# A change to a kernel

A Trainium2 kernel in raw Bass. Each change is traced through the code before it is run; then its result is given, and at the end why.

## The inputs

From the reference program:

~~~python
D_MODEL = 2048
BATCH = 1
SEQ = 512
DEPTH = 1
DEC_BATCH = 8
DEC_SEQ = 1
PAST_LEN = 2048
PAGE_SIZE = 128
HEAD_DIM = 128
N_HEADS = D_MODEL // HEAD_DIM
N_KV_HEADS = 4
KV_GROUP = N_HEADS // N_KV_HEADS
ATT_WIDTH = N_HEADS * HEAD_DIM
KV_WIDTH = N_KV_HEADS * HEAD_DIM
IDX_HEADS = 16
IDX_DIM = 128
IDX_SCALE = (IDX_HEADS * IDX_DIM) ** -0.5
TOPK_MAX = 256
Q_BLOCK = 128
POOL_WINDOWS = (2, 4, 8, 16)
POOL_GROUPS = 4
POOL_WIDTH = D_MODEL // 2
POOL_GROUP_DIM = POOL_WIDTH // POOL_GROUPS
POOL_STATE = max(POOL_WINDOWS) - 1
ROPE_THETA = 10000.0
EPS = 1e-6
IN_SIZES = (ATT_WIDTH, KV_WIDTH, KV_WIDTH, IDX_HEADS * IDX_DIM, IDX_DIM, IDX_HEADS,
            ATT_WIDTH, POOL_WIDTH, POOL_WIDTH, D_MODEL, D_MODEL)
IN_WIDTH = sum(IN_SIZES)
kernel_name = 'dsa_pool_gated_hybrid_step'
_drawn_inputs = setup_inputs
def setup_inputs(seed: int = 0) -> dict:
    key = jax.random.key(seed)
    ks = jax.random.split(key, 20)
    f = jnp.float32
    n_pages = PAST_LEN // PAGE_SIZE
    n_used = DEC_BATCH * n_pages
    n_pool = n_used + max(n_used // 4, 1)
    def nrm(k, shape, s):
        return jax.random.normal(k, shape, f) * s
    page_table = jax.random.permutation(ks[8], n_pool)[:n_used].reshape(DEC_BATCH, n_pages).astype(jnp.int32)
    return {
        'x_prompt': nrm(ks[0], (BATCH, SEQ, D_MODEL), 1.0),
        'x_sample': nrm(ks[1], (DEC_BATCH, DEC_SEQ, D_MODEL), 1.0),
        'c_prompt': nrm(ks[2], (BATCH, D_MODEL), 1.0),
        'c_sample': nrm(ks[3], (DEC_BATCH, D_MODEL), 1.0),
        'cache_k': nrm(ks[4], (DEPTH, n_pool, PAGE_SIZE, N_KV_HEADS, HEAD_DIM), 1.0),
        'cache_v': nrm(ks[5], (DEPTH, n_pool, PAGE_SIZE, N_KV_HEADS, HEAD_DIM), 1.0),
        'cache_kidx': nrm(ks[6], (DEPTH, n_pool, PAGE_SIZE, IDX_DIM), 1.0),
        'state_pool': nrm(ks[7], (DEPTH, DEC_BATCH, POOL_STATE, POOL_WIDTH), 1.0),
        'page_table': page_table,
        'g_norm': 1.0 + nrm(ks[9], (DEPTH, D_MODEL), 0.01),
        'w_ada': nrm(ks[10], (DEPTH, D_MODEL, 3 * D_MODEL), 0.5 * D_MODEL ** -0.5),
        'b_ada': nrm(ks[11], (DEPTH, 3 * D_MODEL), 0.01),
        'w_in': nrm(ks[12], (DEPTH, D_MODEL, IN_WIDTH), D_MODEL ** -0.5),
        'w_pool': nrm(ks[13], (DEPTH, POOL_GROUPS, POOL_GROUP_DIM, POOL_GROUP_DIM), POOL_GROUP_DIM ** -0.5),
        's_pool': 1.0 + nrm(ks[14], (DEPTH, POOL_WIDTH), 0.1),
        'w_a_proj': nrm(ks[15], (DEPTH, ATT_WIDTH, D_MODEL), ATT_WIDTH ** -0.5),
        'w_b_proj': nrm(ks[16], (DEPTH, POOL_WIDTH, D_MODEL), POOL_WIDTH ** -0.5),
        'w_out': nrm(ks[17], (DEPTH, D_MODEL, D_MODEL), D_MODEL ** -0.5),
        'g_final': 1.0 + nrm(ks[18], (D_MODEL,), 0.01),
    }
def setup_inputs(seed=0):
    import zlib
    import numpy as np
    out = dict(_drawn_inputs(seed))
    spreads = {}
    factors = {'g_norm': 5.916, 'b_ada': 4.969, 'g_final': 5.658}
    for name, (base, spread) in spreads.items():
        noise = np.random.default_rng([zlib.crc32(name.encode()), seed]).standard_normal(out[name].shape)
        drawn = base * np.exp(spread * noise) if base else spread * noise
        out[name] = __import__('jax').numpy.asarray(drawn.astype(out[name].dtype))
    for name, factor in factors.items():
        out[name] = (out[name] * factor).astype(out[name].dtype)
    return out
~~~

## The kernel

This version passes the check below. Parts that the changes do not touch are left out, as marked.

~~~python
from contextlib import ExitStack
import numpy as np
import concourse.bass as bass
import concourse.mybir as mybir
F32 = mybir.dt.float32
F32R = mybir.dt.float32r
BF16 = mybir.dt.bfloat16
U32 = mybir.dt.uint32
I32 = mybir.dt.int32
ALU = mybir.AluOpType
ACT = mybir.ActivationFunctionType
AX = mybir.AxisListType
P = 128
D = 2048
KT = D // P
SEQ = 512
NB = 8
TOK = SEQ + NB
HALF = TOK // 2
HEADS = 16
KVH = 4
# ... lines 22 to 28 left out
EPS = 1e-6
ATT_SCALE = P ** -0.5
IDX_SCALE = (HEADS * P) ** -0.5
MASKED = -1e30
TAKEN = -3e38
C_Q, C_K, C_V, C_QI, C_KI, C_WI = 0, 2048, 2560, 3072, 5120, 5248
C_GA, C_U, C_GB, C_MA, C_MB = 5264, 7312, 8336, 9360, 11408
CHUNKS = 4 * NB
# ... lines 37 to 43 stand in the diff
RING_SEM = [RING_AT[u] % STAGES for u in range(ADA_UNITS)]
RING_USE = [RING_SEM[:u].count(RING_SEM[u]) for u in range(ADA_UNITS)]
STAGE_ADA = [RING_SEM.count(i) for i in range(STAGES)]
Q_A, Q_B, Q_C, Q_D, Q_E, Q_F1, Q_F2, Q_G, Q_END = 0, 9, 13, 29, 37, 53, 61, 69, 77
N_A, N_B, N_C, N_D, N_E, N_F1, N_F2, N_G = 0, 9, 11, 27, 35, 51, 59, 67
OFF = [0, 128, 384, 768, 1280]
S_AT = [(0, 0), (1, 0), (0, 128), (2, 0)]
PT_AT = {(qb, kb): sum(4 - k for k in range(kb)) + qb - kb for kb in range(4) for qb in range(kb, 4)}
# ... lines 52 to 60 left out
    at = 0
    def enter(self, i, first, per):
        self.base += self.k
        self.at = self.base + (i - first) * per
# ... lines 65 to 68 left out
        self.at, self.k = self.base, 0
ROW_GROUPS = (slice(0, 5, 4), slice(1, 2, 1), slice(2, 3, 1), slice(3, 4, 1))
def build(nc, t, out):
# ... lines 72 to 78 left out
    def at(name, off, shape, dt=F32):
        size = int(np.prod(shape[1:])) * (2 if dt == BF16 else 4)
        assert off + size <= 229368 - BASE, (name, off, size)
        return nc.alloc_sbuf_tensor_at(name, shape, dt, offset=BASE + off)
    act_hi = at("act_hi", 0, [P, KT, TOK], F32R)
    act_lo = at("act_lo", 33280, [P, KT, TOK], F32R)
# ... lines 85 to 89 left out
    ident = at("ident", A0, [P, P])
    misc = at("misc", A0 + 768, [P, 512])
    qSm = at("qSm", A0 + 2816, [P, 528])
    sgaS = at("sgaS", A0 + 5376, [P, HEADS, NB])
    attS = at("attS", A0 + 5888, [P, HEADS, NB])
    A1 = A0 + 6400
    xs = at("xs", A1, [NB, D])
    scoreS = at("scoreS", A1, [NB, PAST + 8])
    ys = at("ys", A1, [NB, D])
    A2 = A1 + 8256
# ... lines 100 to 106 stand in the diff
    wiW = at("wiW", A2 + 2048, [P, KT, 32])
    mA = at("mA", TAIL, [P, KT, 9])
    mB = at("mB", TAIL + 576, [P, KT, 9])
    tri = at("tri", TAIL + 1152, [P, P])
    rows_cs = at("rows_cs", TAIL + 1664, [P, P])
    rows_cp = at("rows_cp", TAIL + 2176, [16, P])
    rows_b = at("rows_b", TAIL + 2688, [48, P])
    rows_gs = at("rows_gs", TAIL + 3200, [24, P])
    A3 = A2 + 128
    cosT = at("cosT", A3 + 8192, [P, TOK])
    sinT = at("sinT", A3 + 10272, [P, TOK])
    kiT = at("kiT", A3 + 12352, [P, TOK])
    accS = at("accS", A3 + 14432, [P, 1280])
    reluP = at("reluP", A3 + 19552, [P, 1280])
    qiT = [at(f"qiT{p}", A3 + 24672 + 2080 * p, [P, TOK]) for p in range(2)]
    swp = at("swp", A3 + 28832, [P, TOK])
    ebuf = at("ebuf", A3 + 30912, [P, TOK])
    wiT = at("wiT", A3 + 32992, [HEADS, TOK])
    kT = at("kT", A2, [P, KVH, TOK])
# ... lines 126 to 130 left out
    silu_ga = at("silu_ga", BG, [P, HEADS, TOK])
    ktok = at("ktok", A3 + 52224, [P, 4, 512])
    stok = at("stok", A3 + 60416, [NB, 2, 512])
    vT = [at(f"vT{p}", A3 + 64512 + 2080 * p, [P, TOK]) for p in range(2)]
# ... lines 135 to 137 left out
    qiS = at("qiS", A3 + 71232, [P, 288])
    eye8 = at("eye8", A3 + 72384, [HEADS, P])
# ... lines 140 to 148 left out
    pool_hi = at("pool_hi", A2, [P, 8, TOK], F32R)
    pool_lo = at("pool_lo", A2 + 16640, [P, 8, TOK], F32R)
    big1 = at("big1", A2, [P, KT, TOK])
    big2 = at("big2", A2 + 33280, [P, KT, TOK])
    Z0 = A2 + 33280
# ... lines 154 to 158 left out
    pooled = at("pooled", Z0 + 21760, [P, 2, TOK])
# ... lines 160 to 162 left out
    Z = A2 + 66560
    e_back = at("e_back", Z, [P, TOK])
    s_back = at("s_back", Z + 2080, [P, TOK])
# ... lines 166 to 170 left out
    ksel = [at("ksel0", Z + 5216, [P, 2, 512]), at("ksel1", A2 + 12 * 2080, [P, 2, 512])]
    vsel = [at("vsel0", Z + 9312, [P, 2, 512]), at("vsel1", A2 + 14 * 2080, [P, 2, 512])]
    rowf = at("rowf", A1, [NB, 6, 256])
    kselT = at("kselT", A1, [P, KVH, 256])
    pS = at("pS", A1 + 4096, [P, 256])
    pST = at("pST", A1 + 5120, [P, 64])
    oS = at("oS", A1 + 5376, [P, P])
    att_stage = [at(f"att_stage{s}", Z + 5216 + 2048 * s if s < 4 else A1 + 2048 * (s - 4), [P, SEQ])
# ... lines 179 to 181 left out
    gate_unit = [at("gate_unit0", Z + 5216, [P, 2048]), at("gate_unit1", A1, [P, 2048])]
    gate_row = at("gate_row", TAIL + 1664, [NB + 1, 512])
    yrow = at("yrow", A2, [P, 4, D])
    sm = at("sm", Z, [P, KT, 32])
    gate_p = at("gate_p", A2 + 33280, [P, D])
    gate_s = at("gate_s", A2 + 41472, [NB, D])
    gfin = at("gfin", A2 + 49664, [P, D])
    xch = at("xch", A2 + 57856, [P, 4, 512])
# ... lines 190 to 211 left out
    qiS_rows = qiS[:].rearrange("p (r x) -> p r x", x=144)[:, :, 0:P].rearrange("p r (j c) -> p r j c", c=32)
    vS = misc[:, 480:512].rearrange("p (k b) -> p k b", b=NB)
    acc = [ctx.enter_context(nc.psum_tensor(f"acc{p}", [P, 2, 512], F32)) for p in range(2)]
    ps = ctx.enter_context(nc.psum_tensor("ps", [P, 4, 512], F32))
# ... lines 216 to 218 left out
    att_dram = nc.dram_tensor("att_dram", (HEADS, P, SEQ), F32).ap()
# ... lines 220 to 224 left out
    unit_done = [sem(f"unit_done{p}") for p in range(2)]
    acc_free = [sem(f"acc_free{p}") for p in range(2)]
    S = sem
    ksel_new, ksel_landed = ([sem(f"ksel_{n}{p}") for p in range(2)] for n in ("new", "landed"))
    vsel_new, vsel_landed = ([sem(f"vsel_{n}{p}") for p in range(2)] for n in ("new", "landed"))
    w_in, w_ada, w_a, w_b, w_out = (t[n][0] for n in ("w_in", "w_ada", "w_a_proj", "w_b_proj", "w_out"))
    def cols(w, c):
        return w[:, bass.ds(c, P)].rearrange("(k p) n -> p k n", p=P)
    def quarter(w, kq, c):
        return w[kq * 512:(kq + 1) * 512, bass.ds(c, 512)].rearrange("(k p) n -> p k n", p=P)
    def wi_rows(j):
        return acc[1][32 * j:32 * j + HEADS, :, 0:HALF]
# ... lines 237 to 240 left out
    def _(sp):
        def load(q, p, src, first=False):
            if not first:
                sp.wait_ge(lo_ready[p], q - 1 + p)
            k, n = src.shape[1], src.shape[2]
            dst = raw[p][:, 0:k * n].rearrange("p (k n) -> p k n", n=n)
            sp.dma_start(dst, src).then_inc(raw_landed[p], 16)
        def load_ada(u):
# ... lines 249 to 258 stand in the diff
                load(Q_A + 1, 0, cols(w_in, C_QI), first=True)
            if u == LATE + 2:
                sp.wait_ge(S("ring_done"), RING_LAST[1] + 1)
                load(Q_A, 1, cols(w_in, C_KI), first=True)
            load_ada(u)
            if u == 0:
                sp.dma_start(xs[:], t["x_sample"].rearrange("b s d -> (b s) d")).then_inc(S("xs_landed"), 16)
# ... lines 266 to 271 left out
        sp.dma_start(wiW[:], w_in[:, C_WI:C_WI + 32].rearrange("(k p) n -> p k n", p=P)
                     ).then_inc(S("tables_landed"), 16)
        load(Q_A + 1, 1, cols(w_in, C_QI + P))
        sp.wait_ge(S("ring_done"), ADA_UNITS)
        sp.dma_start(cosT[:], t["k_cos"]).then_inc(S("rope_landed"), 16)
        sp.dma_start(sinT[:], t["k_sin"]).then_inc(S("rope_landed"), 16)
        with sp.Fori(1, 8) as i:
            load(Q_A + 1 + i, 0, cols(w_in, C_QI + 256 * i))
            load(Q_A + 1 + i, 1, cols(w_in, C_QI + P + 256 * i))
        for j in range(8):
            load(Q_B + j // 2, j % 2, cols(w_in, C_K + P * j))
        sp.wait_ge(S("ki_tok_ready"), 1)
        sp.dma_start(out["kidx_p"].rearrange("(t p) d -> p t d", p=P), kitok[:]).then_inc(S("out_front"), 16)
# ... lines 285 to 297 stand in the diff
        load(Q_D, 1, cols(w_in, C_U + P))
        load(Q_D + 1, 0, cols(w_in, C_GB))
        load(Q_D + 1, 1, cols(w_in, C_GB + P))
        sp.wait_ge(S("att_stored"), HEADS * 16)
        sp.wait_ge(S("front_done"), 1)
        sp.dma_start(wpool[:], t["w_pool"][0].rearrange("g (c p) d -> p g c d", p=P)).then_inc(S("pool_landed"), 16)
        sp.dma_start(state[:], t["state_pool"][0].rearrange("b s c -> (b s) c")).then_inc(S("pool_landed"), 16)
        sp.dma_start(out["pool_s"][:, 0:STATE - 1, :], t["state_pool"][0, :, 1:STATE, :]).then_inc(S("out_pool"), 16)
        for g in range(4):
            if g:
                load(Q_D + 2 * g + 1, 0, cols(w_in, C_GB + 256 * g))
                load(Q_D + 2 * g + 1, 1, cols(w_in, C_GB + 256 * g + P))
            if g < 3:
                load(Q_D + 2 * g + 2, 0, cols(w_in, C_U + 256 * g + 256))
                load(Q_D + 2 * g + 2, 1, cols(w_in, C_U + 256 * g + 256 + P))
            else:
                load(Q_E, 0, cols(w_in, C_MB))
                load(Q_E, 1, cols(w_b, 0))
# ... lines 316 to 319 left out
        with sp.Fori(Q_E + 1, Q_F1) as q:
            load(q, 0, cols(w_in, P * q + (C_MB - P * Q_E)))
            load(q, 1, cols(w_b, P * q - P * Q_E))
        load(Q_F1, 0, cols(w_in, C_MA))
        load(Q_F1, 1, cols(w_in, C_MA + P))
        with sp.Fori(1, 8) as i:
            load(Q_F1 + i, 0, cols(w_in, C_MA + 256 * i))
            load(Q_F1 + i, 1, cols(w_in, C_MA + 256 * i + P))
        load(Q_F2, 0, cols(w_a, 0))
        load(Q_F2, 1, cols(w_a, P))
# ... lines 330 to 344 left out
        for n in range(2, 2 * 8):
            load(Q_F2 + n // 2, n % 2, cols(w_a, P * n))
# ... lines 347 to 349 left out
            c, part = divmod(n - 4, 3)
            if n >= 4 and part < 2:
                load_gate_unit(4 * c + 2 * part)
                load_gate_unit(4 * c + 2 * part + 1)
            if n >= 7 and part == 0:
# ... lines 355 to 357 left out
        for kq in range(2):
            load(Q_G, kq, quarter(w_out, kq, 0))
# ... lines 360 to 363 left out
        for kq in range(2, 4):
            sp.wait_ge(S("sample_used"), kq - 1)
            load(Q_G + 1, kq - 2, quarter(w_out, kq, 0))
# ... lines 367 to 375 left out
        for c in range(1, 4):
            for kq in range(4):
                sp.wait_ge(S("sample_used"), 4 * c + kq - 1)
                load(Q_G + 2 * c + kq // 2, kq % 2, quarter(w_out, kq, 512 * c))
# ... lines 380 to 389 left out
    def _(pool):
        def low_part(p, a, b):
            return nc.gpsimd.tensor_tensor(wlo[p][:, a:b], raw[p][:, a:b], whi[p][:, a:b].bitcast(F32), ALU.subtract)
        def lo(q, p, n=2048):
            pool.wait_ge(hi_ready[p], q + p)
            for part in range(3):
                low_part(p, part * n // 4, (part + 1) * n // 4)
            low_part(p, 3 * n // 4, n).then_inc(lo_ready[p], 1)
        pool.wait_ge(S("ring_done"), RING_LAST[4] + 1)
# ... lines 399 to 408 stand in the diff
                pool.wait_ge(S("si_T"), u - 2)
# ... lines 410 to 419 stand in the diff
                gather(u)
            lo(Q_B + (j + 2) // 2, j % 2)
        gather(CHUNKS - 1)
# ... lines 423 to 432 stand in the diff
            pool.wait_ge(S("attn_pv"), h)
            value_head(h)
        lo(Q_D, 1)
        with pool.Fori(Q_D + 1, Q_E) as q:
            lo(q, 0)
            lo(q, 1)
        with pool.Fori(Q_E, Q_F1) as q:
# ... lines 440 to 444 left out
            lo(q, 1, n=1024)
        lo(Q_F1, 0)
        lo(Q_F1, 1)
# ... lines 448 to 458 left out
        for n in range(1, 2 * (Q_F2 - Q_F1) + 1):
            lo(Q_F1 + (n + 1) // 2, (n + 1) % 2)
# ... lines 461 to 466 left out
        with pool.Fori(Q_F2 + 1, Q_G) as q:
            lo(q, 0)
            lo(q, 1)
        with pool.Fori(Q_G, Q_END) as q:
            lo(q, 0)
            lo(q, 1)
    @block.scalar
    def _(act):
        def hi(q, p, first=False, n=2048):
            act.wait_ge(raw_landed[p], 16 * (q + p))
            if not first:
                act.wait_ge(unit_done[p], q)
            nc.scalar.copy(whi[p][:, 0:n], raw[p][:, 0:n]).then_inc(hi_ready[p], 1)
# ... lines 480 to 483 left out
        for dst, src in (
                         (rows_cs[:], t["c_sample"].rearrange("b (t p) -> (b t) p", p=P)),
                         (rows_cp[:], t["c_prompt"].rearrange("b (t p) -> (b t) p", p=P)),
                         (ident[:], t["k_ident"]),
# ... lines 488 to 511 left out
        def mod_rows(c):
            act.wait_ge(S("ring_done"), 4 * (c + 1))
# ... lines 514 to 532 left out
        act.wait_ge(S("ring_done"), RING_LAST[2] + 1)
        hi(Q_A + 1, 0, first=True)
        mod_rows(2)
        act.wait_ge(S("ring_done"), RING_LAST[3] + 1)
        hi(Q_A, 1, first=True)
# ... lines 538 to 553 left out
        hi(Q_A + 1, 1)
        hi(Q_A + 2, 0)
        hi(Q_A + 2, 1)
        relu_scores(0, first=True)
        with act.Fori(1, 8) as i:
            hi(Q_A + 2 + i, 0)
            relu_scores(2 * i - 1)
            hi(Q_A + 2 + i, 1)
            relu_scores(2 * i)
        def chunk_keys(u):
            act.wait_ge(S("si_T"), u + 1)
            if u >= 4:
                act.wait_ge(S("si_qk"), u // 4)
            nc.scalar.copy(kiTc[u % 4][:].rearrange("p (c r) -> p r c", r=4),
                           ps[:, 2, :].rearrange("p (r c) -> p r c", r=4)).then_inc(S("si_ka"), 1)
        def block_relu(n, width=512):
            act.wait_ge(S("si_qk"), 2 * n + 2 if n < 4 else 9)
            if n:
                act.wait_ge(S("si_hr"), n)
            nc.scalar.activation(reluS[:, 0:width], ps[:, 3, 0:width], ACT.Relu).then_inc(S("si_relu"), 1)
        def chunks_of_tile(j):
            for u in range(4 * j - 4, 4 * j):
                if u and u % NB == 0:
                    block_relu(u // NB - 1)
                chunk_keys(u)
        relu_scores(15)
        hi(Q_B + 1, 0)
        act.wait_ge(S("idx_acc"), HEADS)
        for j in range(1, 8):
# ... lines 583 to 594 stand in the diff
            act.wait_ge(unit_done[1], q + 1)
            if not first:
                act.wait_ge(S("sga_ready"), h)
            nc.scalar.activation(halves(ebuf[:]), accv[1], ACT.Exp, scale=-1.0).then_inc(S("ega_ready"), 1)
            act.wait_ge(S("nm_ready"), h + 1)
            for b in range(4):
                bank, c = S_AT[b]
# ... lines 602 to 610 left out
        with act.Fori(1, HEADS) as h:
            body_c(h)
        act.wait_ge(S("attn_T"), HEADS)
        nc.scalar.copy(probT[:, 0:512], ps[:, 0, :]).then_inc(S("pt_act"), 1)
        act.wait_ge(S("attn_evac"), HEADS)
        act.dma_start(att_dram[HEADS - 1], silu_ga[:, HEADS - 1, 0:SEQ]).then_inc(S("att_stored"), 16)
        for g in range(4):
            q = Q_D + 2 * g
            hi(q + 1, 0)
            hi(q + 1, 1)
            if g == 0:
                act.wait_ge(S("att_stored"), HEADS * 16)
                act.wait_ge(S("front_done"), 1)
            for j in range(2):
                act.wait_ge(unit_done[j], q + 2)
# ... lines 626 to 628 left out
                hi(q + 2, j)
# ... lines 630 to 632 left out
        def merge_b(j, first=False, n=1024):
            q = Q_E + j
            hi(q + 1, 0)
            if not first:
                act.wait_ge(S("smb_ready"), j)
            nc.scalar.activation(halves(e_back[:]), accv[0], ACT.Exp, scale=-1.0).then_inc(acc_free[0], 1)
            hi(q + 1, 1, n=n)
        merge_b(0, first=True)
        with act.Fori(1, KT - 1) as j:
# ... lines 642 to 644 left out
        def att_high(k):
            act.wait_ge(stage_landed[k % STAGES], 16 * (STAGE_ADA[k % STAGES] + k // STAGES + 1))
            nc.scalar.copy(act_hi[:, k, 0:SEQ], att_stage[k % STAGES][:])
            nc.scalar.copy(act_hi[:, k, SEQ:TOK], attS[:, k, :]).then_inc(S("att_hi_ready"), 1)
# ... lines 649 to 651 left out
        for n in range(2 * (Q_F2 - Q_F1) + 1):
# ... lines 653 to 666 left out
            if n:
                q, p = Q_F1 + (n - 1) // 2, (n - 1) % 2
                hi(q + 1, p)
                if n > 1:
                    act.wait_ge(S("sma_ready"), n - 1)
                nc.scalar.activation(halves(e_back[:]), accv[p], ACT.Exp, scale=-1.0).then_inc(acc_free[p], 1)
# ... lines 673 to 682 left out
        with act.Fori(Q_F2, Q_G - 1) as q:
            hi(q + 1, 0)
            hi(q + 1, 1)
        hi(Q_G, 0)
        for k in range(KT):
            if k < 12:
                act.wait_ge(S("act_spent"), 3 + k // 4 + 1)
            elif k == 12:
                hi(Q_G, 1)
            act.wait_ge(S("m_ready"), k + 1)
            nc.scalar.copy(act_hi[:, k, :], big2[:, k, :]).then_inc(S("m_hi_ready"), 1)
        def out_squares(c, first=False, final=False):
            for q in (Q_G + 2 * c, Q_G + 2 * c + 1):
                if not (final and q == Q_END - 1):
                    hi(q + 1, 0)
                    hi(q + 1, 1)
# ... lines 699 to 720 left out
        with act.Fori(1, 3) as c:
# ... lines 722 to 724 left out
    def _(dve):
# ... lines 726 to 759 left out
        dve.wait_ge(S("xs_T"), 1)
        v.tensor_copy(H[:, :, SEQ:TOK], xsT).then_inc(S("xs_ready"), 1)
# ... lines 762 to 780 left out
        def modulate(g):
# ... lines 782 to 788 left out
            step(v.tensor_tensor(H[:, ks, SEQ:TOK], H[:, ks, SEQ:TOK], mA[:, ks, 1:9], ALU.mult))
            step(v.tensor_tensor(H[:, ks, SEQ:TOK], H[:, ks, SEQ:TOK], mB[:, ks, 1:9], ALU.add))
# ... lines 791 to 802 left out
        def rope(q, p, fills, dst, ready, ready_n, src=None, freed=None, split=None):
            src = accv[p] if src is None else src
            freed = p if freed is None else freed
            dve.wait_ge(unit_done[p], q + 1)
            v.tensor_tensor(halves(dst), src, halves(cosT[:]), ALU.mult)
            v.tensor_tensor(halves(swp[0:64, :]), src[64:128], halves(sinT[64:128, :]), ALU.mult)
            v.tensor_tensor(halves(swp[64:128, :]), src[0:64], halves(sinT[0:64, :]), ALU.mult
                            ).then_inc(acc_free[freed], 1)
            dve.wait_ge(acc_free[freed], fills + 1)
# ... lines 812 to 818 left out
        dve.wait_ge(unit_done[0], Q_A + 1)
# ... lines 820 to 824 left out
        last.then_inc(acc_free[1], 1)
# ... lines 826 to 851 left out
        dve.wait_ge(unit_done[0], Q_A + 1)
# ... lines 853 to 855 left out
        dve.wait_ge(S("ki_T"), 1)
# ... lines 857 to 875 left out
        def kv_rows(j):
# ... lines 877 to 879 left out
            v.tensor_copy(dst[:, :, c:c + P], ps[:, 0, :].rearrange("p (t d) -> p t d", d=P)
                          ).then_inc(S("kv_evac"), 1)
# ... lines 882 to 884 left out
        for j in range(8):
# ... lines 886 to 890 left out
            else:
                dve.wait_ge(unit_done[p], q + 1)
                dve.wait_ge(S("kv_T"), j - 1)
                v.tensor_copy(vS[:, j - 4, :], acc[p][:, 1, SEQ - HALF:HALF])
                v.tensor_copy(halves(vT[p][:]), accv[p]).then_inc(S("kv_ready"), 1)
# ... lines 896 to 909 left out
        dve.wait_ge(S("stok_T"), 1)
        v.tensor_copy(stok[:, 0, :], ps[0:NB, 0, :])
        v.tensor_copy(stok[:, 1, :], ps[0:NB, 2, :]).then_inc(S("stok_ready"), 1)
# ... lines 913 to 924 left out
        def body_c(h, first=False):
            q = Q_C + h
            rope(q, 0, N_C + h, qT[:], S("q_ready"), h + 1)
            kv = h // 4
# ... lines 929 to 953 left out
            v.tensor_tensor(halves(silu_ga[:, h, :]), accv[1], halves(ebuf[:]), ALU.mult).then_inc(acc_free[1], 1)
            dve.wait_ge(acc_free[1], N_C + h + 1)
            v.tensor_copy(sgaS[:, h, :], silu_ga[:, h, SEQ:TOK]).then_inc(S("sga_ready"), 1)
# ... lines 957 to 973 left out
        dve.wait_ge(S("attn_evac"), HEADS)
        dve.wait_ge(S("att_stored"), HEADS * 16)
# ... lines 976 to 978 left out
        for g, w in enumerate(WINDOWS):
            for p in range(2):
                j = 2 * g + p
                dve.wait_ge(unit_done[p], Q_D + 2 * g + 1)
# ... lines 983 to 986 left out
                v.tensor_copy(ext[p][:, :, 15:16], acc[p][:, 1, SEQ - HALF:HALF].unsqueeze(2)).then_inc(acc_free[p], 1)
# ... lines 988 to 1012 left out
            for p in range(2):
# ... lines 1014 to 1019 left out
                v.tensor_tensor(halves(e_back[:]), accv[p], halves(e_back[:]), ALU.mult).then_inc(acc_free[p], 1)
                dve.wait_ge(acc_free[p], N_D + 2 * g + 2)
# ... lines 1022 to 1029 left out
        with dve.Fori(0, KT) as j:
# ... lines 1031 to 1033 left out
            dve.wait_ge(acc_free[0], N_E + j + 1)
# ... lines 1035 to 1040 left out
            dve.wait_ge(unit_done[1], Q_E + j + 1)
            v.tensor_tensor(halves(big2[:, j, :]), accv[1], halves(s_back[:]), ALU.mult).then_inc(acc_free[1], 1)
# ... lines 1043 to 1062 left out
        for n in range(2 * (Q_F2 - Q_F1) + 1):
# ... lines 1064 to 1074 left out
            if n:
                i, p = (n - 1) // 2, (n - 1) % 2
                dve.wait_ge(acc_free[p], N_F1 + i + 1)
# ... lines 1078 to 1111 left out
        for j in range(KT):
            i, p = j // 2, j % 2
            if j == KT - 1:
# ... lines 1115 to 1118 left out
                v.tensor_copy(sm[:, 0:KT - 1, 0:NB], big2[:, 0:KT - 1, SEQ:TOK]).then_inc(S("sm_ready"), 1)
                for k in range(12):
                    m_low(k)
            dve.wait_ge(unit_done[p], Q_F2 + i + 1)
            v.tensor_tensor(halves(big1[:, j, :]), accv[p], halves(big1[:, j, :]), ALU.mult).then_inc(acc_free[p], 1)
            dve.wait_ge(acc_free[p], N_F2 + i + 1)
            v.tensor_tensor(big2[:, j, :], big1[:, j, :], big2[:, j, :], ALU.add).then_inc(S("m_ready"), 1)
            c, part = divmod(j - 3, 3)
# ... lines 1127 to 1131 left out
            if j >= 3 and part == 2 and c < 4:
# ... lines 1133 to 1138 left out
        v.tensor_copy(sm[:, KT - 1, 0:NB], big2[:, KT - 1, SEQ:TOK]).then_inc(S("sm_ready"), 1)
# ... lines 1140 to 1165 left out
        out_rows(0, 3, unit_done[1], Q_G + 2)
# ... lines 1167 to 1183 left out
        def final_rows(i):
            out_rows(3, i, *((S("y_mm"), 10 + i) if i < 3 else (unit_done[1], Q_END)))
        def later_rows(c, final=False):
# ... lines 1187 to 1193 left out
            else:
                out_rows(c, 1, S("y_mm"), 3 * c + 2)
                out_rows(c, 2, S("y_mm"), 3 * c + 3)
                out_rows(c, 3, unit_done[1], Q_G + 2 * c + 2)
        with dve.Fori(1, 3) as c:
# ... lines 1199 to 1204 left out
    def _(pe):
        mm = nc.tensor.matmul
        def tile(q, p, fills, kt=KT, hi_=act_hi, lo_=act_lo, parts=None, free=True, between=None,
                 early=None, spent=False, ks=range(KT), dst=None, hi_first=False):
            if free:
                pe.wait_ge(acc_free[p], fills)
            dst = acc[p] if dst is None else dst
            if hi_first:
                pe.wait_ge(hi_ready[p], q + p)
                for k in range(KT):
                    for x in (hi_, lo_):
                        for a in range(2):
                            mm(dst[:, a, 0:HALF], whi[p][:, k * P:(k + 1) * P], x[:, k, a * HALF:(a + 1) * HALF],
                               start=(k == 0 and x is hi_), stop=False)
                pe.wait_ge(lo_ready[p], q + p)
                for k in range(KT):
                    for a in range(2):
                        last = mm(dst[:, a, 0:HALF], wlo[p][:, k * P:(k + 1) * P], hi_[:, k, a * HALF:(a + 1) * HALF],
                                  start=False, stop=(k == KT - 1))
                last.then_inc(unit_done[p], 1)
                return
            if early is None:
                pe.wait_ge(lo_ready[p], q + p)
            else:
                pe.wait_ge(S("lo_early"), early)
            for k in ks[0:kt]:
                if early is not None and k == 8:
                    pe.wait_ge(lo_ready[p], q + p)
                if parts is not None:
                    pe.wait_ge(parts, k + 1)
                wh, wl = whi[p][:, k * P:(k + 1) * P], wlo[p][:, k * P:(k + 1) * P]
                for n, (w, x) in enumerate(((wh, hi_), (wh, lo_), (wl, hi_))):
                    for a in range(2):
                        last = mm(dst[:, a, 0:HALF], w, x[:, k, a * HALF:(a + 1) * HALF],
                                  start=(k == 0 and n == 0), stop=(k == kt - 1 and n == 2))
                if k == kt - 1:
                    last.then_inc(unit_done[p], 1)
                elif spent and k % 4 == 3:
                    last.then_inc(S("act_spent"), 1)
                if between is not None and k % 4 == 3:
                    between(k // 4)
        def cond_unit(u):
            c = u // 4
            pe.wait_ge(stage_landed[RING_SEM[u]], 16 * (RING_USE[u] + 1))
            for k in range(4):
                last = mm(acc[(c + 1) % 2][32 * k:32 * k + 32, 0, :], cWide[:, 4 * (u % 4) + k, :],
                          ring[RING_AT[u]][:, k * 512:(k + 1) * 512],
                          start=(u % 4 == 0), stop=(u % 4 == 3))
            last.then_inc(S("ring_done"), 1)
        def index_key(a, b):
            tile(Q_A, 1, N_A, parts=S("act_lo_ready"), free=False, ks=range(a, b), dst=ps[:, 2:4, :])
        def first_query(g):
            tile(Q_A + 1, 0, N_A + 1, parts=S("act_lo_ready"), free=False, ks=range(4 * g, 4 * g + 4), dst=ps)
        tr = nc.tensor.transpose
        pe.wait_ge(S("tables_landed"), 11 * 16)
        tr(ps[:, 0, 0:128], rows_cs[:], ident[:])
        tr(ps[:, 1, 0:16], rows_cp[:], ident[0:16, 0:16])
        tr(ps[:, 1, 16:64], rows_b[:], ident[0:48, 0:48])
        tr(ps[:, 1, 64:88], rows_gs[:], ident[0:24, 0:24]).then_inc(S("rows_T"), 1)
        pe.wait_ge(S("cT_ready"), 1)
        def mod_columns(c):
# ... lines 1266 to 1268 left out
            part, g = divmod(ADA_CHUNKS[c], 4)
            if g >= 2:
                pe.wait_ge(S("H_ready"), 4 * g - 7)
            for m in range(4):
                last = mm(modT[g][:, part, m, :], modb[c % 2][:, m * P:(m + 1) * P], sum4, start=True, stop=True)
            last.then_inc(S("mod_T"), 1)
        def wi_product(r):
# ... lines 1276 to 1280 left out
            for a in range(2):
                for j in range(4):
                    k = 4 * r + j
                    last = mm(acc[1][32 * j:32 * j + 32, a, 0:HALF], wiW[:, k, :], H[:, k, a * HALF:(a + 1) * HALF],
                              start=(r == 0), stop=(r == 3))
            if r == 3:
                last.then_inc(unit_done[0], 1)
        def sample_columns_T():
            pe.wait_ge(S("xs_ready"), 1)
            for k in range(KT):
                last = tr(xsT[:, k, :], xs[:, k * P:(k + 1) * P], ident[0:NB, 0:NB])
            last.then_inc(S("xs_T"), 1)
        def token_columns(i):
# ... lines 1294 to 1297 left out
            for k in range(KT):
                last = tr(ps[:, k // 4, (k % 4) * P:(k % 4 + 1) * P], x_tok[:, i, k * P:(k + 1) * P], ident[:])
# ... lines 1300 to 1329 left out
        first_query(3)
        def score(h, p):
            pe.wait_ge(S("qi_ready"), h + 1)
            pe.wait_ge(S("idx_relu"), h)
            for b in (1, 2, 3):
                for n, (x, y) in enumerate(((0, 0), (0, 1), (1, 0))):
                    last = mm(ps[:, b - 1, 0:(b + 1) * P], qis[p][:, x, (b - 1) * P:b * P], kis[:, y, 0:(b + 1) * P],
# ... lines 1337 to 1356 stand in the diff
        with pe.Fori(2, 8) as i:
            tile(Q_A + 1 + i, 0, N_A + 1 + i)
            score(2 * i - 1, 1)
            tile(Q_A + 1 + i, 1, N_A + 1 + i)
            score(2 * i, 0)
        def kv_transpose(j):
            pe.wait_ge(S("kv_ready"), j + 1)
            if j:
                pe.wait_ge(S("kv_evac"), j)
            src = kT[:, j, :] if j < 4 else vT[j % 2][:]
            for b in range(4):
                last = tr(ps[:, 0, b * P:(b + 1) * P], src[:, b * P:(b + 1) * P], ident[:])
            last.then_inc(S("kv_T"), 1)
        def chunk_transpose(u):
# ... lines 1371 to 1373 left out
            for r in range(4):
                last = tr(ps[:, 2, r * P:(r + 1) * P], kib[u % 3][:, r * P:(r + 1) * P], ident[:])
            last.then_inc(S("si_T"), 1)
        def round_scores(k):
            n, r = divmod(k, 2)
            pe.wait_ge(S("si_ka"), 4 * k + 4)
            if r == 0 and n:
                pe.wait_ge(S("si_relu"), n)
            for j in range(4):
                last = mm(ps[32 * j:32 * j + 32, 3, :], qiS[:, 128 * r + 32 * j:128 * r + 32 * j + 32], kiTc[j][:],
                          start=(r == 0), stop=(r == 1))
            last.then_inc(S("si_qk"), 1)
        def block_sum(n, width=512):
            pe.wait_ge(S("si_relu"), n + 1)
            if n:
                pe.wait_ge(S("si_q"), n)
            mm(ps[0:NB, 1, 0:width], wiD, reluS[:, 0:width], start=True, stop=True).then_inc(S("si_hr"), 1)
        def chunk_stages(u):
            if u == 0:
                pe.wait_ge(S("idx_relu"), HEADS)
                pe.wait_ge(S("wiD_ready"), 1)
            if u and u % 4 == 0:
                round_scores(u // 4 - 1)
            if u > 8 and u % 8 == 1:
                block_sum(u // 8 - 1)
            if u < CHUNKS:
                chunk_transpose(u)
        for j in range(8):
            if j >= 6:
                pe.wait_ge(S("kv_ready"), j - 1)
            tile(Q_B + j // 2, j % 2, N_B + j // 2, free=j < 6,
                 between=(lambda s: chunk_stages(4 * j - 4 + s)) if j else None)
            if j == 0:
                score(15, 1)
# ... lines 1408 to 1430 stand in the diff
                last = tr(ps[:, n // 4, (n % 4) * P:(n % 4 + 1) * P],
                          prob[:, OFF[qb] + kb * P:OFF[qb] + (kb + 1) * P], ident[:])
            last.then_inc(S("attn_T"), 1)
        def values(hp1):
            pe.wait_ge(S("pt_act"), hp1)
            pe.wait_ge(S("pt_dve"), hp1)
            pe.wait_ge(S("vcur_ready"), hp1)
            for kb in range(4):
                n = PT_AT[kb, kb]
                last = mm(ps[:, 3, kb * P:512], vcur[:, kb, :], probT[:, n * P:(n + 4 - kb) * P],
                          start=(kb == 0), stop=(kb == 3))
            last.then_inc(S("attn_pv"), 1)
        def logits(h):
            pe.wait_ge(S("q_ready"), h + 1)
            for b in range(4):
                bank, c = S_AT[b]
                o = ps[:, bank, c:c + (b + 1) * P]
                last = mm(o, qT[:, b * P:(b + 1) * P],
# ... lines 1449 to 1455 stand in the diff
            transpose_prob(h)
            tile(Q_C + h, 1, N_C + h)
            values(h)
# ... lines 1459 to 1465 stand in the diff
            tr(ps[0:STATE, p, 128:256], ub[p][:, 16 + SEQ - STATE:16 + SEQ], ident[:])
            tr(ps[0:NB, p, 256:384], ext[p][:, :, 15], ident[:]).then_inc(S("u_T"), 1)
        for g in range(4):
            q = Q_D + 2 * g
            for p in range(2):
                j = 2 * g + p
# ... lines 1472 to 1478 stand in the diff
                    pe.wait_ge(S("u_tok_ready"), j - 1)
                tr(ps[:, p, 0:NB * STATE], state[:, j * P:(j + 1) * P], ident[0:120, 0:120]).then_inc(S("state_T"), 1)
                if p:
                    last_rows(j - 1)
            for p in range(2):
                j = 2 * g + p
                tile(q + 1, p, N_D + 2 * g + 1)
# ... lines 1486 to 1490 left out
                for a in range(2):
                    for c in range(2):
                        last = mm(ps[:, 2 + a, 0:HALF], wpool[:, g, c, p * P:(p + 1) * P],
# ... lines 1494 to 1498 left out
        with pe.Fori(1, KT) as j:
            tile(Q_E + j, 0, N_E + j, early=j + 1)
            tile(Q_E + j, 1, N_E + j, kt=8, hi_=pool_hi, lo_=pool_lo)
        def row_numbers():
            pe.wait_ge(S("rowf_ready"), 1)
            for hf in range(2):
                last = tr(ps[:, 3, hf * NB:(hf + 1) * NB], rowf[:, 5, hf * P:(hf + 1) * P], ident[0:NB, 0:NB])
            last.then_inc(S("rowf_T"), 1)
        def keys_T(b):
            pe.wait_ge(ksel_landed[b % 2], 32 * (b // 2 + 1))
            for kv in range(KVH):
                for hf in range(2):
                    last = tr(ps[:, kv // 2, (kv % 2) * 256 + hf * P:(kv % 2) * 256 + (hf + 1) * P],
                              ksel[b % 2][:, hf, kv * P:(kv + 1) * P], ident[:])
            last.then_inc(S("sa_T"), 1)
        def sample_logits(b):
            pe.wait_ge(S("sa_ka"), b + 1)
            pe.wait_ge(S("sa_kd"), b + 1)
            for kv in range(KVH):
                last = mm(ps[32 * kv:32 * kv + 32, 2, 0:256], qSm[:, 64 * b + 16 * kv:64 * b + 16 * kv + 32],
                          kselT[:, kv, :], start=True, stop=True)
            last.then_inc(S("sa_qk"), 1)
        def sample_prob_T(b):
            pe.wait_ge(S("sa_prob"), b + 1)
            for hf in range(2):
                last = tr(ps[:, 2, 256 + hf * P:256 + (hf + 1) * P], pS[:, hf * P:(hf + 1) * P], ident[:])
            last.then_inc(S("sa_pT"), 1)
        def sample_values(b):
# ... lines 1527 to 1533 left out
            for hf in range(2):
                for kv in range(KVH):
                    last = mm(ps[32 * kv:32 * kv + 32, 3, 64:192], pST[:, 16 * hf + 4 * kv:16 * hf + 4 * kv + 32],
                              vsel[b % 2][:, hf, kv * P:(kv + 1) * P], start=(hf == 0), stop=(hf == 1))
            last.then_inc(S("sa_pv"), 1)
        def sample_columns(b):
            pe.wait_ge(S("sa_o"), b + 1)
            tr(ps[:, 3, 256:384], oS[:], ident[:]).then_inc(S("sa_oT"), 1)
        def sample_steps(n, part):
            if part == 1 and n == 4:
                row_numbers()
            if part == 1 and 0 <= n - 6 < NB:
                sample_prob_T(n - 6)
            if part == 2 and 0 <= n - 6 < NB:
                sample_values(n - 6)
            if part == 2 and 0 <= n - 5 < NB:
                keys_T(n - 5)
            if part == 3 and 0 <= n - 6 < NB:
                sample_columns(n - 6)
            if part == 3 and 0 <= n - 5 < NB:
                sample_logits(n - 5)
        tile(Q_F1, 0, N_F1, hi_first=True)
        for n in range(1, 2 * (Q_F2 - Q_F1)):
            tile(Q_F1 + n // 2, n % 2, N_F1 + n // 2, between=lambda part: sample_steps(n, part), spent=(n == 15))
        def gate_product(u):
# ... lines 1559 to 1563 left out
            for k in range(4):
                last = mm(ps[32 * k:32 * k + 32, 0, :], gate_wide[:, 4 * (u % 4) + k, :],
                          gate_unit[u % 2][:, k * 512:(k + 1) * 512], start=(u % 4 == 0), stop=(u % 4 == 3))
            last.then_inc(S("gate_used"), 1)
        def gate_sum(c):
# ... lines 1569 to 1571 left out
            mm(ps[0:NB + 1, 1, :], sum4, gate_part[:], start=True, stop=True).then_inc(S("gate_summed"), 1)
        def gate_steps(n, quarter_done):
            c, part = divmod(n - 3, 3)
            if n < 3 or c >= 4:
                return
            if part < 2 and quarter_done in (1, 3):
                gate_product(4 * c + 2 * part + quarter_done // 2)
            if part == 2 and quarter_done == 1:
                gate_sum(c)
        tile(Q_F2, 0, N_F2, parts=S("att_split"))
        for n in range(1, 2 * 8):
            tile(Q_F2 + n // 2, n % 2, N_F2 + n // 2, between=lambda part: gate_steps(n, part), spent=(n == 15))
        def sample_sum(c):
            pe.wait_ge(S("srow_ready"), c + 1)
            mm(acc[0][0:NB + 1, 1, :], sum4, srow[:], start=True, stop=True).then_inc(S("srow_mm"), 1)
        def out_chunk(c, first=False, final=False):
# ... lines 1588 to 1593 left out
            for kq, i in products:
# ... lines 1595 to 1597 left out
                if kq == 0:
# ... lines 1599 to 1602 left out
                    elif i in (0, 4):
                        pe.wait_ge(acc_free[0], N_G)
# ... lines 1605 to 1607 left out
                for kk in range(4):
                    k = 4 * kq + kk
                    if i == 4:
                        last = mm(acc[0][32 * kk:32 * kk + 32, 0, :], sm[:, k, :], raw[p][:, kk * 512:(kk + 1) * 512],
# ... lines 1612 to 1618 left out
                    for n, (x, w) in enumerate(trio):
                        last = mm(ps[:, i, :], x, w, start=(k == 0 and n == 0), stop=(k == KT - 1 and n == 2))
# ... lines 1621 to 1627 left out
                if i == order[-1]:
                    last.then_inc(unit_done[p], 1)
        out_chunk(0, first=True)
        with pe.Fori(1, 3) as c:
# ... lines 1632 to 1634 left out
_INS = ['x_prompt', 'x_sample', 'c_prompt', 'c_sample', 'cache_k', 'cache_v', 'cache_kidx', 'state_pool', 'page_table',
        'g_norm', 'w_ada', 'b_ada', 'w_in', 'w_pool', 's_pool', 'w_a_proj', 'w_b_proj', 'w_out', 'g_final']
_OUTS = [('y_p', (SEQ, D), (1, SEQ, D)), ('y_s', (NB, D), (NB, 1, D)),
         ('k_p', (SEQ, 512), (1, 1, SEQ, KVH, P)), ('v_p', (SEQ, 512), (1, 1, SEQ, KVH, P)),
         ('kidx_p', (SEQ, P), (1, 1, SEQ, P)), ('pool_p', (STATE, PW), (1, 1, STATE, PW)),
         ('k_s', (NB, 512), (1, NB, 1, KVH, P)), ('v_s', (NB, 512), (1, NB, 1, KVH, P)),
# ... lines 1641 to 1669 left out
~~~

## The check

Each version is built for the chip and then run in the instruction-level simulator with its race detector on. The run must end, and the outputs must be finite and agree with the reference within bounds. A version can fail by a data race, a semaphore race, a deadlock, NaN or inf, wrong values, a read of memory that it has not written, or a refusal by the build. The simulator fills memory that was never written with NaN and refuses most reads of bytes that still belong to an earlier tile. The race detector takes semaphore waits and drains, with what follows from them, as order. Queue order serves between TensorE's matmuls and transposes, except in the row-tile case below; on another engine it does not order a compute instruction's write after an earlier compute instruction's read, whatever the distance. It also counts as data races, when nothing orders them, two engines on one PSUM bank and 32-partition quadrant, reads included; two matmuls from different row tiles of one tiling mode into one bank and quadrant; and two Pool instructions in which different Q7 cores both read or both write the same 16 partitions, the cores being counted from each operand's start partition. A wait on an engine's compute instruction covers its earlier compute instructions. Most reads of SBUF or PSUM bytes last written under another tensor's name are refused, padding included.

## Change 1, to the kernel above

~~~diff
--- before.py
+++ after.py
@@ -37,7 +37,7 @@
 ADA_CHUNKS = [4, 0, 5, 1, 6, 2, 7, 3]
 RING = 6
 ADA_UNITS = 4 * len(ADA_CHUNKS)
-LATE, LATE_RING = 10, 4
+LATE, LATE_RING = 10, 5
 RING_AT = [u % RING if u < LATE else RING + (u - LATE) % LATE_RING for u in range(ADA_UNITS)]
 RING_LAST = [max(u for u in range(ADA_UNITS) if RING_AT[u] == i) for i in range(RING)]
 STAGES = 8
@@ -100,7 +100,7 @@
     TAIL = A2 + 78336
     ring = [at(f"ring{i}", 66560 + 8192 * i, [P, 2048]) for i in range(RING)]
     x_tok = at("x_tok", A2 + 8192, [P, 4, D])
-    ring += [at(f"ring{RING + i}", A2 + 8192 + 8192 * i, [P, 2048]) for i in range(LATE_RING)]
+    ring += [at(f"ring{RING + i}", A1 if i == 0 else A2 + 8192 * i, [P, 2048]) for i in range(LATE_RING)]
     H = at("H", A2 + 40960, [P, KT, TOK])
     modb = [at(f"modb{c}", A2 + 74240 + 2048 * c, [P, 512]) for c in range(2)]
     cWide = at("cWide", A2, [P, KT, 32])
@@ -249,10 +249,15 @@
             former = [v for v in range(u) if RING_AT[v] == RING_AT[u]]
             if former:
                 sp.wait_ge(S("ring_done"), former[-1] + 1)
+            shared = [v for v in range(u) if RING_SEM[v] == RING_SEM[u]]
+            if shared:
+                sp.wait_ge(S("ring_done"), shared[-1] + 1)
             sp.dma_start(ring[RING_AT[u]][:].rearrange("p (k n) -> p k n", n=512),
                          quarter(w_ada, u % 4, 512 * ADA_CHUNKS[u // 4])).then_inc(stage_landed[RING_SEM[u]], 16)
         for u in range(ADA_UNITS):
             if u == LATE:
+                sp.wait_ge(S("xs_T"), 1)
+            if u == LATE + 1:
                 sp.wait_ge(S("xT_done"), 4)
             if u == LATE + 1:
                 sp.wait_ge(S("ring_done"), RING_LAST[0] + 1)
@@ -285,13 +290,15 @@
         sp.dma_start(out["kidx_s"], kistok[:]).then_inc(S("out_front"), 16)
         load(Q_C, 0, cols(w_in, C_Q))
         load(Q_C, 1, cols(w_in, C_GA))
+        load(Q_C + 1, 0, cols(w_in, C_Q + P))
         sp.wait_ge(S("kv_evac"), 8)
         sp.dma_start(out["k_p"].rearrange("(t p) d -> p t d", p=P), ktok[:]).then_inc(S("out_front"), 16)
         sp.dma_start(out["v_p"].rearrange("(t p) d -> p t d", p=P), vtok[:]).then_inc(S("out_front"), 16)
         sp.wait_ge(S("stok_ready"), 1)
         sp.dma_start(out["k_s"], stok[:, 0, :]).then_inc(S("out_front"), 16)
         sp.dma_start(out["v_s"], stok[:, 1, :]).then_inc(S("out_front"), 16)
-        with sp.Fori(1, HEADS) as h:
+        load(Q_C + 1, 1, cols(w_in, C_GA + P))
+        with sp.Fori(2, HEADS) as h:
             load(Q_C + h, 0, cols(w_in, C_Q + P * h))
             load(Q_C + h, 1, cols(w_in, C_GA + P * h))
         load(Q_D, 0, cols(w_in, C_U))
@@ -399,10 +406,6 @@
         lo(Q_A + 1, 0)
         pool.wait_ge(S("ring_done"), RING_LAST[5] + 1)
         lo(Q_A, 1)
-        with pool.Fori(Q_A + 1, Q_B) as q:
-            lo(q, 1)
-            lo(q + 1, 0)
-        lo(Q_B, 1)
         kx = t["cache_kidx"][0].rearrange("n (g r) d -> (n g) (r d)", r=4)
         def gather(u):
             if u >= 3:
@@ -410,10 +413,17 @@
             nc.gpsimd.indirect_dma_start(
                 kib[u % 3][:], None, kx, bass.IndirectOffsetOnAxis(ap=pgr[:, u:u + 1], axis=0),
                 bounds_check=kx.shape[0] - 1, oob_is_err=False).then_inc(S(f"kib_landed{u % 3}"), 16)
+        lo(Q_A + 1, 1)
         pool.wait_ge(S("pgr_ready"), 1)
         pool.wait_ge(S("act_lo_ready"), KT)
+        pool.wait_ge(unit_done[0], Q_A + 1)
         for u in range(3):
             gather(u)
+        lo(Q_A + 2, 0)
+        with pool.Fori(Q_A + 2, Q_B) as q:
+            lo(q, 1)
+            lo(q + 1, 0)
+        lo(Q_B, 1)
         lo(Q_B + 1, 0)
         for j in range(1, 8):
             for u in range(4 * j - 1, 4 * j + 3):
@@ -423,10 +433,10 @@
         def value_head(h):
             nc.gpsimd.tensor_copy(vcur[:], vtok[:, :, (h // 4) * P:(h // 4) * P + P] if isinstance(h, int) else
                                   vtok[:, :, bass.ds((h // 4) * P, P)]).then_inc(S("vcur_ready"), 1)
+        lo(Q_C + 1, 0)
         pool.wait_ge(S("kv_evac"), 8)
         pool.wait_ge(S("si_hr"), 5)
         value_head(0)
-        lo(Q_C + 1, 0)
         with pool.Fori(1, HEADS) as h:
             lo(Q_C + h, 1)
             lo(Q_C + h + 1, 0)
@@ -583,12 +593,13 @@
             chunks_of_tile(j)
             hi(Q_B + 1 + j // 2, j % 2)
         chunks_of_tile(8)
+        hi(Q_C + 1, 0)
         block_relu(3)
         block_relu(4, width=1)
         def body_c(h, first=False):
             q = Q_C + h
-            hi(q + 1, 0)
             if not first:
+                hi(q + 1, 0)
                 act.wait_ge(S("attn_T"), h)
                 nc.scalar.copy(probT[:, 0:512], ps[:, 0, :]).then_inc(S("pt_act"), 1)
             hi(q + 1, 1)
@@ -1337,20 +1348,23 @@
                               start=(n == 0), stop=(n == 2))
             last.then_inc(S("idx_mm"), 1)
         tile(Q_A + 1, 1, N_A + 1, hi_first=True)
-        pe.wait_ge(acc_free[0], N_A + 2)
-        pe.wait_ge(S("ki_ready"), 1)
-        for b in (1, 2, 3):
-            tr(ps[:, 3, (b - 1) * 16:b * 16], wiT[:, b * P:(b + 1) * P], ident[0:HEADS, 0:HEADS])
-        mm(ps[:, 3, 48:56], eye8[:], wiT[:, SEQ:TOK], start=True, stop=True)
-        tr(ps[0:NB, 1, 0:P], kiT[:, SEQ:TOK], ident[:])
-        for b in range(4):
-            last = tr(ps[:, 0, b * P:(b + 1) * P], kiT[:, b * P:(b + 1) * P], ident[:])
-        last.then_inc(S("ki_T"), 1)
+        def key_columns():
+            pe.wait_ge(acc_free[0], N_A + 2)
+            pe.wait_ge(S("ki_ready"), 1)
+            for b in (1, 2, 3):
+                tr(ps[:, 3, (b - 1) * 16:b * 16], wiT[:, b * P:(b + 1) * P], ident[0:HEADS, 0:HEADS])
+            mm(ps[:, 3, 48:56], eye8[:], wiT[:, SEQ:TOK], start=True, stop=True)
+            tr(ps[0:NB, 1, 0:P], kiT[:, SEQ:TOK], ident[:])
+            for b in range(4):
+                last = tr(ps[:, 0, b * P:(b + 1) * P], kiT[:, b * P:(b + 1) * P], ident[:])
+            last.then_inc(S("ki_T"), 1)
         def first_score(part):
-            if part == 1:
+            if part == 0:
+                key_columns()
+            if part == 2:
                 pe.wait_ge(S("ki_tok_ready"), 1)
                 score(0, 0)
-        tile(Q_A + 2, 0, N_A + 2, between=first_score)
+        tile(Q_A + 2, 0, N_A + 2, between=first_score, free=False)
         score(1, 1)
         tile(Q_A + 2, 1, N_A + 2)
         score(2, 0)
@@ -1408,23 +1422,26 @@
             else:
                 kv_transpose(j - 1)
         tile(Q_C, 0, N_C, between=lambda s: chunk_stages(CHUNKS - 4 + s))
-        chunk_stages(CHUNKS)
-        kv_transpose(7)
-        chunk_stages(CHUNKS + 1)
-        pe.wait_ge(S("si_relu"), 4)
-        for r in range(2):
-            for j in range(4):
-                last = mm(ps[32 * j:32 * j + 32, 3, 0:1], qiS[:, 128 * r + 32 * j:128 * r + 32 * j + 32],
-                          kiT[:, SEQ + 4 * r + j:SEQ + 4 * r + j + 1], start=(r == 0), stop=(r == 1))
-        last.then_inc(S("si_qk"), 1)
-        pe.wait_ge(S("kv_evac"), 8)
-        for kv in range(KVH):
-            tr(ps[0:NB, 0, kv * P:(kv + 1) * P], kT[:, kv, SEQ:TOK], ident[:])
-        for kv in range(KVH):
-            last = tr(ps[0:NB, 2, kv * P:(kv + 1) * P], vS[:, kv, :], ident[:])
-        last.then_inc(S("stok_T"), 1)
-        block_sum(4, width=1)
-        pe.wait_ge(S("stok_ready"), 1)
+        def index_rest(part):
+            if part == 0:
+                chunk_stages(CHUNKS)
+                kv_transpose(7)
+            if part == 1:
+                chunk_stages(CHUNKS + 1)
+                pe.wait_ge(S("si_relu"), 4)
+                for r in range(2):
+                    for j in range(4):
+                        last = mm(ps[32 * j:32 * j + 32, 3, 0:1], qiS[:, 128 * r + 32 * j:128 * r + 32 * j + 32],
+                                  kiT[:, SEQ + 4 * r + j:SEQ + 4 * r + j + 1], start=(r == 0), stop=(r == 1))
+                last.then_inc(S("si_qk"), 1)
+            if part == 2:
+                pe.wait_ge(S("kv_evac"), 8)
+                for kv in range(KVH):
+                    tr(ps[0:NB, 0, kv * P:(kv + 1) * P], kT[:, kv, SEQ:TOK], ident[:])
+                for kv in range(KVH):
+                    last = tr(ps[0:NB, 2, kv * P:(kv + 1) * P], vS[:, kv, :], ident[:])
+                last.then_inc(S("stok_T"), 1)
+                block_sum(4, width=1)
         def transpose_prob(hp1):
             pe.wait_ge(S("prob_ready"), hp1)
             for (qb, kb), n in PT_AT.items():
@@ -1449,7 +1466,9 @@
                           kT[:].rearrange("p k n -> p (k n)")[:, bass.ds((h // 4) * TOK, (b + 1) * P)]
                           if not isinstance(h, int) else kT[:, h // 4, 0:(b + 1) * P], start=True, stop=True)
             last.then_inc(S("attn_qk"), 1)
-        tile(Q_C, 1, N_C)
+        pe.wait_ge(S("kv_ready"), 8)
+        tile(Q_C, 1, N_C, between=index_rest)
+        pe.wait_ge(S("stok_ready"), 1)
         logits(0)
         with pe.Fori(1, HEADS) as h:
             tile(Q_C + h, 0, N_C + h)
@@ -1459,7 +1478,6 @@
             logits(h)
         tile(Q_D, 0, N_D)
         transpose_prob(HEADS)
-        values(HEADS)
         def last_rows(j):
             p = j % 2
             pe.wait_ge(S("u_ready"), j + 1)
@@ -1472,7 +1490,7 @@
                 if j >= 2:
                     tile(q, p, N_D + 2 * g)
                 if j == 0:
-                    tile(q, 1, N_D)
+                    tile(q, 1, N_D, between=lambda part: values(HEADS) if part == 0 else None)
                     pe.wait_ge(S("pool_landed"), 32)
                     pe.wait_ge(S("attn_evac"), HEADS)
                 if j >= 2:
~~~

### Trace

1. Hunks in order:
- `LATE_RING` goes from 4 to 5; `RING_AT`, `RING_SEM`, `RING_USE`, `STAGE_ADA` follow.
- `ring[6]` moves to A1 (the bytes of `xs`); `ring[7..10]` lie at A2+8192 to A2+40960.
- SP: `load_ada` waits for the former user of the same semaphore; unit 10 waits on `xs_T`, unit 11 on `xT_done`.
- SP: `load(Q_C + 1, 0)` precedes the k/v stores, `load(Q_C + 1, 1)` follows them; the loop starts at 2.
- Pool: the first three gathers move ahead of most index `lo` calls, with a new `unit_done[0]` wait; `lo(Q_C + 1, 0)` precedes `value_head(0)`.
- ACT: `hi(Q_C + 1, 0)` precedes `block_relu(3)`.
- PE: key transposes go inside `tile(Q_A + 2, 0, free=False)`, `score(0, 0)` to part 2.
- PE: the index remainder goes inside `tile(Q_C, 1)`; `values(HEADS)` goes inside `tile(Q_D, 1)`.

2. Ring by hand. Units 0..9 use slots 0..5, 0..3; units 10..14 use 6..10, unit 15 uses 6, unit 30 uses 6, unit 31 uses 7. Modulo 8, slots 8, 9, 10 use semaphores 0, 1, 2. Semaphore 2 serves units 2, 8, 14, 19, 24, 29. `RING_USE` for unit 14 is 2, so PE waits for 48. Could unit 14 start while unit 8 is in flight? The new wait is `ring_done >= 9`, and unit 8 was consumed by then. Each DMA adds its 16 only after the former is used. `RING_LAST` of slots 0..5 stays 6, 7, 8, 9, 4, 5, so the ACT and Pool waits on it hold. `STAGE_ADA` is recomputed and `att_high` uses it.

3. Bytes. A1 to A2 is 8256 bytes and a ring slot 8192, so `ring6` fits. Slot 10 ends at A2+40960, the start of `H`. `cWide` ends at A2+2048 and is untouched.

4. Does `ring6` overwrite `xs` while it is read? The printed PE reader is `sample_columns_T`, whose last transpose increments `xs_T`; unit 10 waits for it. That function waits `xs_ready >= 1`, the DVE's signal on `xs`. `scoreS` and later tenants of A1 belong to a phase behind the ring; the DVE lines for it are left out. Slots from 7 on, over `x_tok`, keep `xT_done >= 4`, and the raw loads follow it. The position of `sample_columns_T` among the first ten cond units is left out as well.

5. Gathers. Do the `lo` counts survive? Pool runs (1,0), (0,1), (1,1), then gathers, (2,0), the loop q=2..8 with (q,1), (q+1,0), then (9,1), (10,0). Each parity is once per unit and ascending. `kib` sits at a left-out address. `act_lo_ready >= 16` covers the readers of `H` that make the split, and `unit_done[0] >= 1` is `wi_product(3)`, the PE reader of `H` and `wiW`. The old code already gathered while late scores ran, so the buffers of scoring coexist with `kib`.

6. Can Pool hang here? `lo(2,0)` now stands behind `pgr_ready`, and `tile(Q_A + 2, 0)` needs `lo_ready[0] >= 2` before `key_columns` gives `ki_T`. A cycle would need `pgr_ready` issued by the DVE after its `ki_T` wait. The producing line is left out. `act_lo_ready` and `unit_done[0] >= 1` are both earlier than any `ki_T`. `hi(2,0)` on ACT needs `unit_done[0] >= 2` from `first_query(3)` and a raw load behind `lo(1,0)`, neither behind `ki_T`.

7. `free=False`. The tile writes `acc[0]` for k=0..3 before `acc_free[0] >= 2` is waited for. Is something still reading `acc[0]`? Unit (Q_A+1, 0) went to `dst=ps`, the key to `ps[:, 2:4, :]`, `wi_product` to `acc[1]`. Its last users are cond chunk 7, `acc[(7+1)%2] = acc[0]`, read by ACT `mod_rows(7)`, whose `modb` feeds `mod_columns(7)`, and those columns, written to `acc[0]` too and read by the modulation ahead of the last `act_lo_ready`, waited for by PE. `acc[0]` is free. `key_columns` writes the ps banks in part 0, after both waits. Score 0 in part 2 waits for `ki_tok_ready`. The rope of unit (2,0) raises `acc_free[0]` to 3, what `tile(Q_A + 3, 0)` expects.

8. SP around Q_C. `load(14,0)` waits `lo_ready[0] >= 13`, i.e. `lo(13,0)`, issued at j=6. `load(14,1)` waits `lo_ready[1] >= 14`, i.e. `lo(13,1)`, after `stok_ready`. Does `stok_ready` need load (14,1)? It needs `tile(Q_C, 1)`, whose weights are (13,1). No cycle.

9. ACT `hi(14,0)` waits `unit_done[0] >= 14`, from `tile(Q_C, 0)` at k=15; that tile's stages 28..31 need `chunk_keys` up to 30, all issued earlier. `block_relu(3)` then waits `si_qk >= 8`, from stage 32 in `tile(Q_C, 1)`. That tile needs `lo(13,1)`: `gather(30)` before it needs `si_T >= 28`, met in the j=7 tile. Pool's `lo(14,0)` follows `gather(31)` and needs nothing later.

10. `tile(Q_C, 1)` on `acc[1]`. V tiles release through `kv_ready`, not `acc_free`. The removed block held the `kv_ready >= 8` wait inside `kv_transpose(7)`; the new explicit `pe.wait_ge(S("kv_ready"), 8)` closes that before the first write. Part 0: `round_scores(7)` in bank 3 needs `si_ka >= 32`; transpose 7 in bank 0 needs `kv_evac >= 7`. Part 1: `block_sum(3)` in bank 1, then bank 3 column 0 after `si_relu >= 4`. Part 2: banks 0 and 2 after `kv_evac >= 8`, then `block_sum(4)` after `si_relu >= 5` and `si_q >= 4`. ACT supplies relu 4 from `si_qk` 9 and `si_hr` 4. `logits(0)` still follows `stok_ready` and `q_ready >= 1`.

11. ACT `body_c(0)` skips `hi(14,0)` and takes `hi(14,1)`, after `unit_done[1] >= 14`. Loop heads take both. The SP loop from h=2 begins at (15,0), so no unit is doubled.

12. `values(HEADS)` in `tile(Q_D, 1)` part 0. The tile needs `acc_free[1] >= 27` from head 15's gate and `lo(29,1)`. The order tile, then values is that of every loop trip. `value_head(15)` needs `attn_pv >= 15`. The `attn_evac >= 16` wait of PE stands after the tile, and bank 3 has no other writer there. No hang.

13. Weighing: no printed line gives a fault. The riskiest new access is the early `acc[1]` write in `tile(Q_C, 1)`, closed by the `kv_ready >= 8` wait, with `ring6` over `xs` next, closed by `xs_T`. Residual doubt lies in unseen placements: the `pgr_ready` producer, the address of `kib`, first writers of A1. The forecast is a pass.

Verdict before the run: it passes the check (chance of passing: 75 in 100).

### Result

The version passed the check.

## Why change 1 passed

A near version deadlocked:

~~~text
DeadlockException: Deadlock detected!
simulate(): machine quiescent with 14 timeline(s) still parked — deadlock:
  Core 0: SP waits for DVE, DVE waits for PE, PE waits for ACT, ACT waits for SP.
  The program has branches, so an instruction said to be still to come may never run.
  Core 0: SP is stuck at I-329 (DMACopy, kernel.py:297): stok_ready (Sem140) is 0 and must be >= 1. DVE I-2781 (TensorCopy, kernel.py:921) would add 1, but comes 2 instructions after I-2778, where DVE is stuck.
  Core 0: DVE is stuck at I-2778 (TensorCopy, kernel.py:893): si_hr (Sem170) is 3 and must
~~~

From that version to this one:

~~~diff
--- before.py
+++ after.py
@@ -291,4 +291,5 @@
         load(Q_C, 0, cols(w_in, C_Q))
         load(Q_C, 1, cols(w_in, C_GA))
+        load(Q_C + 1, 0, cols(w_in, C_Q + P))
         sp.wait_ge(S("kv_evac"), 8)
         sp.dma_start(out["k_p"].rearrange("(t p) d -> p t d", p=P), ktok[:]).then_inc(S("out_front"), 16)
@@ -297,5 +298,6 @@
         sp.dma_start(out["k_s"], stok[:, 0, :]).then_inc(S("out_front"), 16)
         sp.dma_start(out["v_s"], stok[:, 1, :]).then_inc(S("out_front"), 16)
-        with sp.Fori(1, HEADS) as h:
+        load(Q_C + 1, 1, cols(w_in, C_GA + P))
+        with sp.Fori(2, HEADS) as h:
             load(Q_C + h, 0, cols(w_in, C_Q + P * h))
             load(Q_C + h, 1, cols(w_in, C_GA + P * h))
~~~

The riskiest spot is `hi(Q_C + 1, 0)` on ACT, now ahead of `block_relu(3)`. It first waits `raw_landed[0] >= 16*14 = 224`, so it needs SP's load of unit (14, 0). The line that keeps this right is `load(Q_C + 1, 0, cols(w_in, C_Q + P))`, placed before SP's waits for `kv_evac` 8 and `stok_ready`. It waits only for `lo_ready[0] >= 13`, given by `lo(13, 0)` at j=6.

In the near version that load was the first trip of `Fori(1, HEADS)`, behind `stok_ready`. The message shows SP stuck there, with DVE stuck on `si_hr` at 3. The fourth increment is `block_sum(3)`, which waits `si_relu >= 4` from `block_relu(3)`. That stood behind `hi(14, 0)`, which waited for SP's load. This is the printed cycle SP, DVE, PE, ACT. The message is cut off before the PE and ACT lines, so their exact waits are read from the code.

In the kernel before the change, `hi(q + 1, 0)` stood in `body_c(0)`, after both relus, so a load behind `stok_ready` was harmless. Unit (14, 1) may still load after `stok_ready`: its `hi` comes in `body_c(0)`. The deciding rule comes from the code: each engine runs its stream in order, and no wait may depend on an increment that stands behind it.

On a chip. No chip run of this version is shown, and a pass in the simulator leaves that open.

The trace in hindsight. Steps 8 and 9 decide it, but only in part. Step 8 shows what `load(14,0)` waits for and asks about a cycle only for (14,1). Step 9 names just `unit_done[0] >= 14` for `hi(14,0)` and omits the wait for `raw_landed[0]` at 224, the edge that hung the near version. The cycle through `block_relu(3)` and `stok_ready` is never drawn. 

Steps 4 (`xs_ready`, the A1 tenants), 5 (`kib` address), 6 (`pgr_ready`) and 7 (`mod_rows(7)` as reader of `acc[0]`) rest on left-out lines, as does the claim in step 9 about `chunk_keys` up to 30. The pass settles these doubts for the simulator only.

To carry over. When an operand conversion is moved ahead of other work on one engine, follow its wait to the load that feeds it, and check that no wait ahead of that load on the issuing queue depends on the work now standing behind the conversion.
